# A change to a kernel

A Trainium2 kernel in Tile. Each change is traced through the code before it is run; then its result is given, and at the end why.

## The inputs

From the reference program:

~~~python
D_MODEL = 1024
BATCH = 1
SEQ = 1024
DEPTH = 1
DEC_BATCH = 1
DEC_SEQ = 64
PAST_LEN = 512
CHUNK = 64
RET_HEADS = 4
RET_DK = 128
RET_DV = 128
GLA_HEADS = 4
GLA_DK = 64
GLA_DV = 128
GLA_RANK = 16
GLA_TAU = 16.0
D_FF = 2816
CONV_W = 3
ROPE_BASE = 10000.0
EPS = 1e-6
RET_W = RET_HEADS * RET_DV
GLA_W = GLA_HEADS * GLA_DV
MIX_W = RET_W + GLA_W
IN_WIDTHS = (RET_HEADS * RET_DK, RET_HEADS * RET_DK, RET_W, RET_W,
             GLA_HEADS * GLA_DK, GLA_HEADS * GLA_DK, GLA_W, GLA_W, GLA_RANK)
D_IN = sum(IN_WIDTHS)
kernel_name = "hybrid_retention_gla_convffn_stream_step"
_drawn_inputs = setup_inputs
def setup_inputs(seed: int = 0) -> dict:
    key = jax.random.key(seed)
    ks = jax.random.split(key, 24)
    n = jax.random.normal
    f = jnp.float32
    return {
        "x_prompt": n(ks[0], (BATCH, SEQ, D_MODEL), f),
        "x_sample": n(ks[1], (DEC_BATCH, DEC_SEQ, D_MODEL), f),
        "c_prompt": n(ks[2], (BATCH, D_MODEL), f),
        "c_sample": n(ks[3], (DEC_BATCH, D_MODEL), f),
        "state_ret": 0.5 * n(ks[4], (DEPTH, DEC_BATCH, RET_HEADS, RET_DK, RET_DV), f),
        "state_gla": 0.5 * n(ks[5], (DEPTH, DEC_BATCH, GLA_HEADS, GLA_DK, GLA_DV), f),
        "cache_ffn_conv": n(ks[6], (DEPTH, DEC_BATCH, CONV_W - 1, D_FF), f),
        "w_ada": 0.3 * D_MODEL ** -0.5 * n(ks[7], (DEPTH, D_MODEL, 6 * D_MODEL), f),
        "b_ada": 0.02 * n(ks[8], (DEPTH, 6 * D_MODEL), f),
        "g_norm_mix": 1.0 + 0.05 * n(ks[9], (DEPTH, D_MODEL), f),
        "w_in": D_MODEL ** -0.5 * n(ks[10], (DEPTH, D_MODEL, D_IN), f),
        "w_a2": GLA_RANK ** -0.5 * n(ks[11], (DEPTH, GLA_RANK, GLA_HEADS * GLA_DK), f),
        "b_a2": 0.1 * n(ks[12], (DEPTH, GLA_HEADS * GLA_DK), f),
        "g_ret_norm": 1.0 + 0.05 * n(ks[13], (DEPTH, RET_W), f),
        "g_gla_norm": 1.0 + 0.05 * n(ks[14], (DEPTH, GLA_W), f),
        "w_out": MIX_W ** -0.5 * n(ks[15], (DEPTH, MIX_W, D_MODEL), f),
        "g_norm_ffn": 1.0 + 0.05 * n(ks[16], (DEPTH, D_MODEL), f),
        "w_ffn_in": D_MODEL ** -0.5 * n(ks[17], (DEPTH, D_MODEL, 2 * D_FF), f),
        "conv_w": 0.5 * n(ks[18], (DEPTH, CONV_W, D_FF), f),
        "conv_b": 0.02 * n(ks[19], (DEPTH, D_FF), f),
        "w_ffn_out": D_FF ** -0.5 * n(ks[20], (DEPTH, D_FF, D_MODEL), f),
        "g_final": 1.0 + 0.05 * n(ks[21], (D_MODEL,), f),
    }
def setup_inputs(seed=0):
    import zlib
    import numpy as np
    out = dict(_drawn_inputs(seed))
    spreads = {}
    factors = {'state_gla': 5.733,
     'cache_ffn_conv': 5.81,
     'g_ret_norm': 8.0,
     'g_gla_norm': 8.0,
     'conv_b': 34.574}
    for name, (base, spread) in spreads.items():
        noise = np.random.default_rng([zlib.crc32(name.encode()), seed]).standard_normal(out[name].shape)
        drawn = base * np.exp(spread * noise) if base else spread * noise
        out[name] = __import__('jax').numpy.asarray(drawn.astype(out[name].dtype))
    for name, factor in factors.items():
        out[name] = (out[name] * factor).astype(out[name].dtype)
    return out
~~~

## The kernel

This version passes the check below. Parts that the changes do not touch are left out, as marked.

~~~python
from contextlib import ExitStack
from functools import partial
from types import SimpleNamespace
import numpy as np
import concourse.bass as bass
import concourse.tile as tile
from concourse import mybir
from concourse.masks import make_identity
from concourse._compat import with_exitstack
F32 = mybir.dt.float32
F32R = mybir.dt.float32r
I32 = mybir.dt.int32
AF = mybir.ActivationFunctionType
ALU = mybir.AluOpType
PSUM = bass.MemoryType.PSUM
P = 128
# ... lines 17 to 20 left out
CW = 384
# ... lines 22 to 39 left out
KK_ON_VECTOR = (1, 3, 5)
# ... lines 41 to 68 left out
        self.flow, self.eng, self.rate, self.fixed = flow, eng, rate, fixed
# ... lines 70 to 82 left out
class Flow:
# ... lines 84 to 87 left out
    def start(self, gen, delay=0.0):
        s = [gen, self.t + delay, False, False]
        self.side.append(s)
# ... lines 91 to 113 left out
class Order:
    def __init__(self, slots, slack):
        self.ops, self.slack = [], slack
        self.bufs, self.got, self.freed = slots, {k: [] for k in slots}, {}
    def op(self, eng, cost, fn, deps=(), get=None, put=(), late=0.15, at=0.0):
        o = SimpleNamespace(eng=eng, cost=cost, fn=fn, deps=list(deps), get=get, put=put,
                            late=late, at=at, rank=0.0, end=None)
        self.ops.append(o)
        return o
    def emit(self):
# ... lines 124 to 142 left out
        while left:
# ... lines 144 to 149 left out
            if o.get:
                self.got[o.get[0]].append(o.get[1])
# ... lines 152 to 163 left out
):
    nc = tc.nc
    ctx.enter_context(tc.manual_schedule())
    flow = Flow()
    T = nc.tensor
    V = Engine(flow, nc.vector, 960.0, 0.08)
    S = Engine(flow, nc.scalar, 1200.0, 0.09)
    G = Engine(flow, nc.gpsimd, 470.0, 0.09)
# ... lines 172 to 181 left out
    def bank(pool=ps_mm, tag="mm"):
# ... lines 183 to 186 left out
    G.memset(ones, 1.0)
    def rows(ap):
        return ap.rearrange("(k p) -> k p", p=P)
    def mm(out, lhsT, rhs, start, stop, more=False):
        T.matmul(out, lhsT, rhs, start=start, stop=stop, skip_group_check=more)
        n = int(np.prod(rhs.shape[1:]))
        flow.t += max(n / 2400 + 0.0025, 0.108) if rhs.dtype == F32R else max(n / 600, 0.213)
    def tr(out, in_, n=P):
        T.transpose(out=out, in_=in_, identity=ident[0:n, 0:n])
        flow.t += 0.11
    def mm3(out, trip, first=True, last=True, tick=True):
        n = len(trip)
        for i, (sh, sl, mh, ml) in enumerate(trip):
            mm(out, sh, mh, first and i == 0, False)
            mm(out, sh, ml, False, False)
            mm(out, sl, mh, False, last and i == n - 1)
# ... lines 203 to 207 left out
    def ring_load(src, nk, ncol):
# ... lines 209 to 211 left out
        ring.append([False])
# ... lines 213 to 219 left out
    def plan(src, nk, ncol):
        units.append((src, nk, ncol))
    def load_unit():
        loaded.append((*ring_load(*units[len(loaded)]), flow.t))
    def split_unit():
# ... lines 225 to 229 left out
        S.copy(out=hi, in_=raw)
# ... lines 231 to 233 left out
        lows.append((low, flow.t + LOW_WAIT))
        split.append((hi, lo))
    def do_lows(force=False):
        while lows and (force or flow.t >= lows[0][1]):
            lows.pop(0)[0]()
# ... lines 239 to 245 left out
    flow.pump = pump
    def take(n=1):
        out = []
        for u in range(done[0], done[0] + n):
# ... lines 250 to 256 left out
            out.append(split[u])
# ... lines 258 to 265 left out
    def rsqrt_steps(v, n, tag, out, w=P):
        ii = smallp[0].tile([P, n], I32, tag=tag + "i", name=tag + "i", bufs=2)[0:w]
        V.tensor_scalar(out=ii, in0=v.bitcast(I32), scalar1=1, scalar2=None,
                        op0=ALU.logical_shift_right)
        yield
        jj = smallp[0].tile([P, n], I32, tag=tag + "j", name=tag + "j", bufs=2)[0:w]
        V.tensor_scalar(out=jj, in0=ii, scalar1=-1, scalar2=0x5F3759DF,
                        op0=ALU.mult, op1=ALU.add)
# ... lines 274 to 285 left out
        out.append(r)
# ... lines 287 to 299 left out
    def load_x(t):
# ... lines 301 to 303 left out
        else:
            G.memset(xt[SMP:P, :], 0.0)
            nc.sync.dma_start(out=xt[0:SMP, :], in_=x_sample[0])
    wt = {}
    def wa_load(which, q, half):
        wa = wt[which, q, half] = headp.tile([P, 4, 256], F32, tag="wa", name="wa", bufs=WA_BUFS)
        c0 = which * D + q * 256
        nc.sync.dma_start(out=wa, in_=w_ada[0, half * 512:half * 512 + 512, c0:c0 + 256]
# ... lines 312 to 316 left out
    at = 0
# ... lines 318 to 329 left out
    T.transpose(out=pv[:, 0:16], in_=cr, identity=ident[0:16, 0:16])
    S.activation(out=csil.rearrange("p k j -> p j k"),
                 in_=pv[:, 0:16].rearrange("p (j k) -> p j k", j=2), func=AF.Silu)
# ... lines 333 to 340 left out
        V.tensor_copy(out=v1, in_=pv[:, 0:NV1])
        V.tensor_scalar(out=bp1, in0=vec("bada", 0, 48), scalar1=1.0, scalar2=None, op0=ALU.add)
        V.tensor_scalar(out=ghalf, in0=vec("ggla", 0, 4), scalar1=0.5, scalar2=None, op0=ALU.mult)
# ... lines 344 to 368 left out
        S.activation(out=junk, in_=xs[c * 3 + j], func=AF.Square, accum_out=ssqs[c][:, j:j + 1])
    def norm_steps(c):
        vv = small.tile([P, 3], F32, tag="vv", name="vv", bufs=3)
        V.tensor_scalar(out=vv, in0=ssqs[c], scalar1=1.0 / D, scalar2=EPS, op0=ALU.mult,
                        op1=ALU.add)
# ... lines 374 to 384 left out
    S.copy(out=c4[:, :, 0:2], in_=csil)
    V.tensor_tensor(out=c4[:, :, 2:4], in0=csil, in1=c4[:, :, 0:2].bitcast(F32), op=ALU.subtract)
    fold = const.tile([4, 2], F32, name="fold")
    V.tensor_tensor(out=fold, in0=ident[0:4, 0:2], in1=ident[0:4, 2:4], op=ALU.add)
    def wa_hi(which, q, half):
        wa = wt[which, q, half]
        hi = headp.tile([P, 4, 256], F32R, tag="whi", name="whi", bufs=WH_BUFS)
        S.copy(out=hi, in_=wa)
        wt[which, q, half] = (hi, wa)
    def wa_lo(which, q, half):
        hi, wa = wt[which, q, half]
        lo = headp.tile([P, 4, 256], F32R, tag="wlo", name="wlo", bufs=WL_BUFS)
        V.tensor_tensor(out=lo, in0=wa, in1=hi.bitcast(F32), op=ALU.subtract)
        wt[which, q, half] = (hi, lo)
    def mod_mm(which, q, half, low):
        if half + low == 0:
            wt[which, q] = bank(ps_o, "o")
        pr = wt[which, q]
        hi, lo = wt[which, q, half]
        for i in range(4):
            kk = half * 4 + i
            if low:
                mm(pr[0:2, 0:256], c4[:, kk, 0:2], lo[:, i, :], False, kk == KD - 1)
            else:
                mm(pr[0:4, 0:256], c4[:, kk, :], hi[:, i, :], kk == 0, False)
    def mod_copy(which, q):
        sr = wt[which, q, "r"] = headp.tile([4, 256], F32, tag="rows", name="rows", bufs=1)
        S.copy(out=sr, in_=wt[which, q][0:4, 0:256])
    def mod_turn(which, q):
        sr = wt[which, q, "r"]
        pm = wt[which, q, "m"] = bank(ps_st, "st")
        for i in range(2):
            mm(pm[:, 2 * i:2 * i + 2], sr[:, i * P:(i + 1) * P], fold, True, True)
# ... lines 418 to 420 left out
    def accumulate(acc, w, kk, j):
        if kk == 0:
            V.tensor_scalar(out=acc, in0=w, scalar1=csil[:, kk, j:j + 1], scalar2=None,
                            op0=ALU.mult)
        else:
            V.scalar_tensor_tensor(out=acc, in0=w, scalar=csil[:, kk, j:j + 1], in1=acc,
                                   op0=ALU.mult, op1=ALU.add)
    def mod_loads(todo, out):
        for which, dst, q in todo:
            for kk in range(0, KD, 2):
                while not ring_free() or len(loaded) <= len(split) or len(out) > 1:
                    yield 0.3
                out.append((*ring_load(w_ada[0, kk * P:(kk + 2) * P, which * D + q * 512:
                                             which * D + q * 512 + 512], 2, 512), flow.t))
                yield 0.3
    def mod_piece(which, dst, q, loads):
        accs = [attn.tile([P, 512], F32, tag=f"acc{j}", name=f"acc{j}", bufs=1) for j in range(2)]
        for kk in range(0, KD, 2):
            while not loads or flow.t < loads[0][2] + 5.0:
                yield 0.3
            raw, used, _ = loads.pop(0)
            for i in range(2):
                for j in range(2):
                    while V.behind() > VECTOR_LIMIT or S.behind() > SCALAR_LIMIT:
                        yield 0.3
                    if j and phase[0] == "ret":
                        if kk + i == 0:
                            S.activation(out=accs[1], in_=raw[:, i, :], func=AF.Copy,
                                         scale=csil[:, 0, 1:2])
                        else:
                            pr = qkp.tile([P, 512], F32, tag="gt", name="prod", bufs=2)
                            S.activation(out=pr, in_=raw[:, i, :], func=AF.Copy,
                                         scale=csil[:, kk + i, 1:2])
                            G.tensor_tensor(out=accs[1], in0=accs[1], in1=pr, op=ALU.add)
                    else:
                        accumulate(accs[j], raw[:, i, :], kk + i, j)
# ... lines 457 to 461 left out
        sums = small.tile([P, 4, 2], F32, tag="msum", name="msum", bufs=2)
# ... lines 463 to 528 left out
        S.copy(out=h[c][k][0], in_=hw[c, k])
# ... lines 530 to 532 left out
    def make_h(c, k):
# ... lines 534 to 536 left out
        h_lo(c, k, G)
# ... lines 538 to 561 left out
    def ev_gla(p, name, scale):
        lst = qk[p, name] = []
        slots = qs if name == "q" else ks
        def f(c, w, ps):
            t = slots.get()
            if w < CW:
                G.memset(t[:, w:CW], 0.0)
            S.mul(out=t[:, 0:w], in_=ps[:, 0:w], mul=scale)
            lst.append(t)
        return f
    def gate_gla(m):
        def f(c, w, ps):
# ... lines 574 to 580 left out
            else:
                V.scalar_tensor_tensor(out=gt[:, 0:w], in0=gt[:, 0:w], scalar=1.0,
                                       in1=ps[:, 0:w], op0=ALU.add, op1=ALU.mult)
                G.tensor_tensor(out=mt[:, 0:w], in0=mt[:, 0:w], in1=gt[:, 0:w], op=ALU.mult)
# ... lines 585 to 595 left out
    def enter_gla():
        head_ctx.close()
        attn = attn_ctx.enter_context(tc.tile_pool(name="attn", bufs=3, reuse_waits="tile"))
        glap = gla_ctx.enter_context(tc.tile_pool(name="glap", bufs=3, reuse_waits="tile"))
        rga = glap.tile([P, KD, 16], F32, tag="rga", name="rga", bufs=1)
        nc.sync.dma_start(out=rga, in_=w_in[0, :, C_GA:C_GA + 16].rearrange("(k p) c -> p k c", p=P))
        wa2 = glap.tile([32, 256], F32, name="wa2", bufs=1)
        for i in range(2):
            nc.sync.dma_start(out=wa2[16 * i:16 * i + 16, :], in_=w_a2[0])
        tmask = glap.tile([P, 128 + 64 * len(LEVELS)], I32, name="tmask", bufs=1)
        nc.sync.dma_start(out=tmask, in_=t_mask)
        wga = glap.tile([P, KD, 32], F32R, tag="wga", name="wga", bufs=1)
        S.copy(out=wga[:, :, 0:16], in_=rga)
        V.tensor_tensor(out=wga[:, :, 16:32], in0=rga, in1=wga[:, :, 0:16].bitcast(F32),
                        op=ALU.subtract)
        return attn, glap, wga, wa2, tmask
# ... lines 612 to 620 left out
    def add_wa(which, q):
        for half in range(2):
            if (which, q) != (SC, 0):
                ld[which, q, half] = op("SP", 1.46, partial(wa_load, which, q, half),
                                         get=("wa", (which, q, half)))
    def add_unit():
# ... lines 627 to 629 left out
        ul[u] = op("Pool", 2.3, lambda: lows.pop(0)[0](G), [uh[u]] + ([ul[u - 1]] if u else []))
    def add_mod(which, q):
        prev = []
        for half in range(2):
            a = (which, q, half)
# ... lines 635 to 638 left out
            for low in range(2):
                prev = [op("PE", 0.44 if q else 0.86, partial(mod_mm, which, q, half, low),
                           [lo if low else hi] + prev, get=("o", (which, q)) if half + low == 0 else None,
# ... lines 642 to 649 left out
    def add_norm(c):
        sq = [op("ACT", 1.04, partial(norm_sum, c, j), [ld["x", c, j]] if c else [], late=DMA_LATE)
              for j in range(3)]
        steps = norm_steps(c)
        prev = sq
        for _ in range(12):
            prev = [op("DVE", 0.07, partial(next, steps, None), prev)]
        scl[c] = [op("DVE", 0.66, partial(norm_scale, c, j, V), prev) for j in range(3)]
    def add_h(c, k):
        t = op("PE", 0.33, partial(h_turn, c, k), scl[c], get=("sc", (c, k)))
        m = ("ACT", 0.56, S) if k % 2 else ("DVE", 0.6, V)
        a = op(*m[:2], partial(h_mod, c, k, m[2]), [t, sto[SC, k // 2], sto[SH, k // 2]],
               get=("hf", (c, k)), put=(("sc", (c, k)),))
        b = op("ACT", 0.42, partial(h_hi, c, k), [a])
        lov[c, k] = op("Pool", 0.95, partial(h_lo, c, k, G), [b], put=(("hf", (c, k)),))
    def add_first(k):
        for u in range(3):
            prev = [lov["f", u]] if k else []
            lov["f", u] = op("PE", 0.48, partial(first3, 0, b0, (k,), (u,)),
                             [lov[0, k], ul[u]] + prev)
    for which, q in LOADS:
        if which == "u":
            add_unit()
        elif which == "x":
            ld["x", 1, q] = op("SP", 1.46, partial(load_x, 3 + q))
        else:
            add_wa(which, q)
    vop = op("PE", 0.1, vec_turn, at=VEC_AT, get=("sc", "v"))
    vop = op("DVE", 0.4, vec_copy, [vop], put=(("sc", "v"),))
    add_mod(SC, 0)
    add_norm(0)
    add_mod(SH, 0)
    for q in range(4):
        add_h(0, 2 * q)
        add_h(0, 2 * q + 1)
        add_first(2 * q)
        add_first(2 * q + 1)
        if q == NORM1_AT:
            add_norm(1)
        if q == 3:
            for k in range(H_AHEAD):
                add_h(1, k)
        if q < 3:
            add_mod(SC, q + 1)
            add_mod(SH, q + 1)
    order.t = {"SP": LOADS_AT, "ACT": 4.1, "DVE": 4.0, "Pool": 2.0, "PE": 4.0}
    order.emit()
    for j in range(3):
        load_x(6 + j)
    for i in range(3):
        ev3[i](0, WID[0], b0[i])
    hs = [(c, k) for c in (1, 2) for k in range(KD)]
    for i in range(2 * KD):
        c, k = hs[i]
        if k == 0:
            banks = [bank() for _ in range(3)]
        if i + H_AHEAD < 2 * KD:
            make_h(*hs[i + H_AHEAD])
        first3(c, banks, (k,))
        if i == 0:
            for j in range(3):
                norm_sum(2, j)
        if i == 2:
            for _ in norm_steps(2):
                pass
            for j in range(3):
                norm_scale(2, j, S)
        if k == KD - 1:
            for m in range(3):
                ev3[m](c, WID[c], banks[m])
        if i == 2 * KD - H_AHEAD:
            attn, glap, wga, wa2, tmask = enter_gla()
    release(3)
    while len(loaded) < 5:
        load_unit()
    split_unit()
    split_unit()
    do_lows(True)
    vs = Slots(attn, [P, 3, 256], "v", 3)
    att = glap.tile([P, 3, 2, P], F32, name="att", bufs=1)
    G.memset(att, 0.0)
    qbd, sbd = [], []
    for i in range(QBD_BUFS):
        z = glap.tile([P, 3, 2, 64], F32, name=f"qbd{i}", bufs=1)
        G.memset(z, 0.0)
        qbd.append(z)
    for i in range(3):
        z = glap.tile([P, 2, P], F32, name=f"sbd{i}", bufs=1)
        G.memset(z, 0.0)
        sbd.append(z)
    ons = Slots(glap, [P, 3, 2, P], "on", 1)
    vts = {}
    def vproj(c0):
        u = take(2)
        vt = vts[c0] = []
        for c in range(NC3):
            v = vs.get()
            for j in range(3):
                ps = bank()
                trip = []
                for k in range(KD):
                    hi, lo = u[k // 4]
                    a = h[c][k]
                    sl = slice(j * P, (j + 1) * P)
                    trip.append((a[0][:, sl], a[1][:, sl], hi[:, k % 4, :], lo[:, k % 4, :]))
                mm3(ps[:, 0:256], trip)
                S.copy(out=v[:, j, :], in_=ps[:, 0:256])
                flow.tick()
            vt.append(v)
        release(2)
    ga, bt = [], [[], []]
    def decays():
        es, bs, due = [], [], []
        for p in range(2):
            for c in range(NC3):
                w = WID[c]
                px = bank(ps_sc, "sc")
                mm(px[:, 0:w], wa2[:, p * P:(p + 1) * P], ga[c][:, 0:w], True, True)
                e = attn.tile([P, CW], F32, tag=("t1", "t2")[p], name="e", bufs=3)
                b = glap.tile([P, CW], F32, tag="b", name="b", bufs=6)
                S.activation(out=e[:, 0:w], in_=px[:, 0:w], func=AF.Abs, bias=vec("ba2", p))
                V.tensor_scalar(out=b[:, 0:w], in0=px[:, 0:w], scalar1=vec("ba2", p), scalar2=0.0,
                                op0=ALU.add, op1=ALU.min)
                es.append(e)
                bs.append(b)
                yield 1.2
        for func, arg in ((AF.Exp, {"scale": -1.0}), (AF.Ln, {"bias": 1.0})):
            S.busy += TABLE_LOAD
            for i, (e, b) in enumerate(zip(es, bs)):
                w = WID[i % NC3]
                S.activation(out=e[:, 0:w], in_=e[:, 0:w], func=func, **arg)
                if func == AF.Ln:
                    if w < CW:
                        G.memset(b[:, w:CW], 0.0)
                    G.after(S)
                    G.tensor_tensor(out=b[:, 0:w], in0=b[:, 0:w], in1=e[:, 0:w], op=ALU.subtract)
                    due.append(G.busy)
        S.busy += TABLE_LOAD
        for p in range(2):
            for c in range(NC3):
                while flow.t < due[3 * p + c] - 1.0:
                    yield 0.3
                b = bs[3 * p + c]
                V.after(G)
                for j in range(3):
                    sl = slice(j * P, (j + 1) * P)
                    V.tensor_tensor_scan(out=b[:, sl], data0=ones.broadcast_to([P, P]),
                                         data1=b[:, sl], initial=0.0, op0=ALU.mult, op1=ALU.add)
                bt[p].append(b)
                due[3 * p + c] = V.busy
                yield 0.3
    def gla(p, c0):
        for hd in range(2):
            nc.sync.dma_start(out=sbd[2][hd * 64:hd * 64 + 64, hd, :],
                              in_=state_gla[0, 0, 2 * p + hd])
        ops = []
        for c in range(NC3):
            ops += [(c, o) for o in ("diag", 0, 1, 2, "kh", 3, "qe", 4, 5, 6)]
# ... lines 808 to 814 stand in the diff
            if o == "qe":
                qe = live[c, "qe"] = attn.tile([P, CW], F32, tag="qe", name="qe", bufs=2)
                S.activation(out=qe, in_=b, func=AF.Exp, scale=1.0 / GTAU)
                eL = live[c, "eL"] = small.tile([P, 3], F32, tag="eL", name="eL", bufs=2)
                S.activation(out=eL, in_=b3[:, :, P - 1], func=AF.Exp, scale=1.0 / GTAU)
            elif o == "kh":
                kh = live[c, "kh"] = attn.tile([P, CW], F32, tag="t1", name="kh", bufs=3)
                G.tensor_tensor(out=kh.rearrange("p (j t) -> p j t", t=P), in0=b3,
                                in1=b3[:, :, P - 1:P].broadcast_to([P, 3, P]), op=ALU.subtract)
                S.after(G)
                S.activation(out=kh, in_=kh, func=AF.Exp, scale=-1.0 / GTAU)
# ... lines 826 to 832 stand in the diff
                S.after(G)
                S.activation(out=dv[:, :, 0:cc], in_=dv[:, :, 0:cc], func=AF.Exp,
                             scale=-1.0 / GTAU)
                S.activation(out=dv[:, :, cc:2 * cc], in_=dv[:, :, cc:2 * cc], func=AF.Exp,
                             scale=1.0 / GTAU)
        def pre2(c, o):
            q, k = qk[p, "q"][c], qk[p, "k"][c]
            if isinstance(o, int):
                (V if o in KK_ON_VECTOR else G).after(S)
            if o == "qe":
                qe = live[c, "qe"]
                G.tensor_tensor(out=qe, in0=qe, in1=q, op=ALU.mult)
            elif o == "kh":
                kh = live[c, "kh"]
                V.tensor_tensor(out=kh, in0=kh, in1=k, op=ALU.mult)
# ... lines 848 to 855 stand in the diff
                d5 = dd.rearrange("p (j n two t) -> p j n two t", j=3, two=2, t=cc)
                for hd in range(2):
# ... lines 858 to 864 stand in the diff
        def fin(c, o):
            q, k = qk[p, "q"][c], qk[p, "k"][c]
            if o == "diag":
                for hd in range(2):
                    r = slice(hd * 64, hd * 64 + 64)
                    pd = bank(ps_sc, "sc")
                    for j in range(3):
                        sl = slice(j * P, (j + 1) * P)
                        mm(pd[:, sl], k[r, sl], q[r, sl], True, True)
                    V.copy_predicated(
                        out=att[:, :, hd, :],
                        mask=tmask[:, 0:P][:, None, :].broadcast_to([P, 3, P]),
                        data=pd[:, 0:CW].rearrange("p (j t) -> p j t", t=P))
            elif o == "kh":
                kh = live.pop((c, "kh"))
                pk = bank(ps_sc, "sc")
                for j in range(3):
                    tr(pk[:, j * P:(j + 1) * P], kh[:, j * P:(j + 1) * P])
                khT = live[c, "khT"] = attn.tile([P, CW], F32, tag="kT", name="khT", bufs=2)
# ... lines 884 to 893 stand in the diff
                V.copy_predicated(
                    out=ao[:, :, :, 1, :],
                    mask=tmask[:, mo:mo + 64].rearrange("p (n t) -> p n t", t=cc)[:, None, :, :]
                    .broadcast_to([P, 6, 64 // cc, cc]),
                    data=pl[:, 0:CW].rearrange("p (g n t) -> p g n t", g=6, t=cc))
            elif o != "qe":
                j = o[1]
                if j == 0:
                    live[c, "on"] = (ons.get(),
                                     small.tile([P, 6], F32, tag="gss", name="gss", bufs=2))
                on, ss = live[c, "on"]
                v, qe, khT, eL = vts[c0][c], live[c, "qe"], live[c, "khT"], live[c, "eL"]
                gi = c * 3 + j
                sst = cur["s"] if gi < 8 else sbd[2]
                sl = slice(j * P, (j + 1) * P)
                po = bank(ps_o, "o")
                pst = po[:, 256:512]
                if sst is not None:
                    mm(po[:, 0:256], qe[:, sl], sst.rearrange("p h e -> p (h e)"), True, False)
                for hd in range(2):
                    mm(po[:, hd * P:(hd + 1) * P], att[:, j, hd, :], v[:, j, hd * P:(hd + 1) * P],
                       sst is None, sst is None or hd == 1)
                mm(pst, khT[:, sl], v[:, j, :], True, True)
                ns = sbd[gi % 2]
                for hd in range(2):
                    r = slice(hd * 64, hd * 64 + 64)
                    if sst is None:
                        V.tensor_copy(out=ns[r, hd, :], in_=pst[r, hd * P:(hd + 1) * P])
                    else:
                        V.scalar_tensor_tensor(out=ns[r, hd, :], in0=sst[r, hd, :],
                                               scalar=eL[r, j:j + 1],
                                               in1=pst[r, hd * P:(hd + 1) * P], op0=ALU.mult,
                                               op1=ALU.add)
                S.copy(out=on[:, j, :, :], in_=po[:, 0:256])
                for hd in range(2):
                    junk = small.tile([P, P], mybir.dt.bfloat16, tag="junk", name="junk", bufs=2)
                    S.activation(out=junk, in_=on[:, j, hd, :], func=AF.Square,
                                 accum_out=ss[:, 2 * j + hd:2 * j + hd + 1])
                cur["s"] = ns
                if gi >= 7:
                    dst = o_gla_p if gi == 7 else o_gla_s
                    for hd in range(2):
                        nc.sync.dma_start(out=dst[0, 0, 2 * p + hd],
                                          in_=ns[hd * 64:hd * 64 + 64, hd, :])
                if j == 2:
                    vs.free()
                    tails_.append(flow.start(gla_tail(p, c, on, ss), 1.0))
        pres = [x for x in ops if not isinstance(x[1], tuple)]
        due, at = {}, 0
        while p == 0 and len(bt[0]) < DECAYS_FIRST:
            yield 0.3
        for c, o in ops:
            goal = len(pres)
            if (c, o) in pres:
                goal = min(goal, pres.index((c, o)) + LEVELS_AHEAD + 1)
            elif c < NC3 - 1:
                goal = pres.index((c + 1, "diag")) + OUT_AHEAD
            while at <= goal and at <= len(pres):
                if at < len(pres):
                    pc, po = pres[at]
                    while len(bt[p]) <= pc or len(qk[p, "q"]) <= pc or len(qk[p, "k"]) <= pc:
                        yield 0.5
                    while max(G.behind(), S.behind()) > LEVEL_LIMIT:
                        yield 0.2
                    pre1(pc, po)
                if at:
                    pre2(*pres[at - 1])
                    due[pres[at - 1]] = max(V.busy, G.busy, S.busy)
                at += 1
                yield LEVEL_STEP
            while isinstance(o, tuple) and len(vts.get(c0, ())) <= c:
                yield 0.5
            while flow.t < due.get((c, o), 0.0) + LEVEL_LATE:
                yield 0.2
            if isinstance(o, tuple):
                while V.behind() > OUT_LIMIT:
                    yield 0.2
            fin(c, o)
            yield OUT_STEP if isinstance(o, tuple) else 0.2
    tails_ = []
    def gla_tail(p, c, on, ss):
        w = WID[c]
        ms = small.tile([P, 6], F32, tag="ms", name="ms", bufs=2)
        V.tensor_scalar(out=ms, in0=ss, scalar1=1.0 / P, scalar2=EPS, op0=ALU.mult, op1=ALU.add)
# ... lines 978 to 988 left out
        for hd in range(2):
# ... lines 990 to 1003 left out
    for c in range(NC3):
        w = WID[c]
        ps = bank()
        for k in range(KD):
            mm(ps[0:32, 0:w], wga[:, k, :], h[c][k][0][:, 0:w], k == 0, False)
            mm(ps[0:16, 0:w], wga[:, k, 0:16], h[c][k][1][:, 0:w], False, k == KD - 1)
        gt = glap.tile([32, CW], F32, tag="ga", name="ga", bufs=3)
        S.copy(out=gt[:, 0:w], in_=ps[0:32, 0:w])
        ga.append(gt)
# ... lines 1013 to 1041 left out
    def ev_ret(hd, name):
        lst = qk[hd, "r" + name] = []
        slots = qs if name == "q" else ks
        def f(c, w, ps):
            s0 = c * CW
            t = slots.get()
            t1 = attn.tile([P, CW], F32, tag="t1", name="t1", bufs=3)
            t2 = attn.tile([P, CW], F32, tag="t2", name="t2", bufs=3)
            V.tensor_tensor(out=t1[:, 0:w], in0=ps[:, 0:w], in1=tcos[:, s0:s0 + w], op=ALU.mult)
            V.tensor_tensor(out=t2[0:64, 0:w], in0=ps[64:128, 0:w], in1=tsin[64:128, s0:s0 + w],
                            op=ALU.mult)
            V.tensor_tensor(out=t2[64:128, 0:w], in0=ps[0:64, 0:w], in1=tsin[0:64, s0:s0 + w],
                            op=ALU.mult)
            if w < CW:
                G.memset(t[:, w:CW], 0.0)
            G.tensor_tensor(out=t[:, 0:w], in0=t1[:, 0:w], in1=t2[:, 0:w], op=ALU.add)
            lst.append(t)
# ... lines 1059 to 1072 left out
    def ret(hd, c0, vo, last):
# ... lines 1074 to 1077 left out
        for c in range(NC3):
# ... lines 1079 to 1083 left out
            for j in range(3):
                sl = slice(j * P, (j + 1) * P)
                mm(psc[:, sl], k[:, sl], q[:, sl], True, True)
            att = attn.tile([P, 3, P], F32, tag="qe", name="ratt", bufs=2)
# ... lines 1088 to 1090 left out
            for j in range(3):
                sl = slice(j * P, (j + 1) * P)
                tr(pk[:, sl], k[:, sl])
            kz = attn.tile([P, CW], F32, tag="kT", name="kz", bufs=2)
# ... lines 1095 to 1109 left out
            for j in range(3):
                gi = c * 3 + j
                sl = slice(j * P, (j + 1) * P)
# ... lines 1113 to 1116 left out
                if sst is not None:
                    mm(po[:, P:2 * P], q[:, sl], sst, True, True)
                mm(po[:, 0:P], att[:, j, :], v[:, j, vo:vo + P], True, True)
                mm(pst, kz[:, sl], v[:, j, vo:vo + P], True, True)
# ... lines 1121 to 1142 left out
            tails_.append(flow.start(ret_tail(hd, c, on, mv), 1.0))
# ... lines 1144 to 1146 left out
        V.tensor_scalar(out=ve, in0=mv[:, :, 1], scalar1=EPS, scalar2=None, op0=ALU.add)
# ... lines 1148 to 1186 left out
    def split_mix(c):
        w = WID[c]
        for i, k in enumerate((4, 5, 6, 7, 0, 1, 2, 3)):
            mh, ml = act_pair()
            S.copy(out=mh[:, 0:w], in_=mix[c][k][:, 0:w])
            (V if i % 2 else G).tensor_tensor(out=ml[:, 0:w], in0=mix[c][k][:, 0:w],
# ... lines 1193 to 1228 left out
    V.tensor_tensor(out=fold64, in0=ident[:, 0:SMP], in1=ident[:, SMP:P], op=ALU.add)
# ... lines 1230 to 1240 left out
        V.tensor_tensor(out=out, in0=a, in1=b, op=ALU.subtract)
    def plus(out, a, b):
        V.tensor_tensor(out=out, in0=a, in1=b, op=ALU.add)
    def cut(hi, lo, src):
        S.copy(out=hi, in_=src)
        V.tensor_tensor(out=lo, in0=src, in1=hi.bitcast(F32), op=ALU.subtract)
# ... lines 1247 to 1250 left out
    def load_x(n):
# ... lines 1252 to 1257 left out
        cs = slice(m * P, (m + 1) * P)
# ... lines 1259 to 1261 left out
        if c == 2:
            G.memset(xt[SMP:P, 2, :], 0.0)
# ... lines 1264 to 1286 left out
    def norm2(c, sqs):
        pn = pair("dA") if c < 2 else pair("dX")
        vv = fw.tile([P, 3], F32, tag="vv", name="vv", bufs=2)
        for j in range(3):
            mm(pn[:, 0, j:j + 1], sqs[:, j * P:(j + 1) * P], ones, True, True)
        V.tensor_scalar(out=vv, in0=pn[:, 0, 0:3], scalar1=1.0 / D, scalar2=EPS, op0=ALU.mult,
                        op1=ALU.add)
        rstd = rsqrt(vv, 3, "n")
        yield 2.5
        for j in range(3):
            mm(pn[:, 1, j * P:(j + 1) * P], rstd[:, j:j + 1].broadcast_to([P, P]), ident, True,
               True)
        for k in range(KD):
# ... lines 1300 to 1306 left out
            elif k == 3:
                sums_b(1, 2 * CW - HT, HT, G)
# ... lines 1309 to 1319 left out
    raws, sums, combos, freed = {}, {}, {}, set()
# ... lines 1321 to 1352 left out
        sums[q, n] = True
# ... lines 1354 to 1384 left out
    for c in range(NC3):
        w = WID[c]
        sqs = wo.tile([P, CW], F32, tag="sqs", name="sqs", bufs=2)
        if w < CW:
            G.memset(sqs[:, w:CW], 0.0)
        for n, m in enumerate(M_ORDER[c]):
# ... lines 1391 to 1394 left out
            if 0 < i < NC3 * KD - 3:
                xr.append(load_x(i + 3))
# ... lines 1397 to 1434 left out
        if c < 2:
            n2.append(flow.start(norm2(c, sqs), 3.0))
    flow.drain(*n2)
    flow.pump = lambda: None
# ... lines 1439 to 1446 left out
    def dst(q, n, half):
        o = 2 if q % 2 == 0 else 0
        return abt[q, n][:, o + half * HT:o + half * HT + HT]
    def view(ap):
        return ap.rearrange("p (b t) -> p b t", b=2)
    def conv(q, n):
        f = q // 2 + KF * n
        ab = abt[q, n]
        def first():
            cv = cvt[q // 2, n] = ab_tile("cv")
            G.tensor_copy(out=tails[:, 0, :, f], in_=ab[:, SEQ:SEQ + 2])
            G.tensor_copy(out=tails[:, 1, :, f], in_=ab[:, T2:T2 + 2])
# ... lines 1459 to 1474 left out
    def gate(q, n):
# ... lines 1476 to 1485 left out
        small_lo.append(lo)
    def y_sums(q):
# ... lines 1488 to 1491 left out
        def one():
            while small_lo:
                small_lo.pop(0)()
# ... lines 1495 to 1498 left out
        def two():
# ... lines 1500 to 1506 left out
        aux.extend([("D", one, 1.4), ("D", two, 1.4)])
    def run_aux(budget):
        while aux:
# ... lines 1510 to 1512 left out
            aux.pop(0)
# ... lines 1514 to 1517 left out
    def product(q, p, k0=0, k1=4):
# ... lines 1519 to 1524 left out
        for k in range(k0, k1):
            for a, b in ((0, 0), (0, 1), (1, 0)):
                for c in range(2):
                    mm(o[:, c, 0:HQ], t[:, a, k, :], x[:, b, k, c * HQ:(c + 1) * HQ],
                       first and k == 0 and a + b == 0, k == 3 and a == 1, not first)
    def evict_in(q, p):
        if p == 1:
            for n in range(2):
                abt[q, n] = ab_tile("ab" if q % 2 else "ab0")
                if q % 2 == 0:
                    G.memset(abt[q, n][:, 0:2], 0.0)
# ... lines 1536 to 1581 left out
        S.copy(out=cw, in_=pv[:, 0, 0:88])
        S.copy(out=ch, in_=pv[:, 0, 88:132])
# ... lines 1584 to 1589 left out
        V.tensor_tensor(out=et, in0=w1, in1=c1, op=ALU.mult)
# ... lines 1591 to 1632 left out
    V.tensor_scalar(out=negG, in0=G2[:, :, 0], scalar1=-1.0, scalar2=None, op0=ALU.mult)
# ... lines 1634 to 1749 left out
    def prep_out(n):
        st = osteps[n]
        kind, p = st[:2]
        if kind == "M":
            i = st[2]
            c, y = main_slots(n)
            w = rw.pop(n) if p == 7 else C1[:, i]
            cut(c[:, 0], c[:, 1], w)
            cut(y[:, 0], y[:, 1], ry.pop(n))
        elif kind == "A":
            u, i, k = st[2:]
            c = oc[n] = wp.tile([P, 2, 2, 256], F32R, tag="hi", name="hi", bufs=3)
            cs = slice(u * 256, u * 256 + 256)
            if p == 5:
                w = C2[:, i:i + k, cs]
            elif p == 4:
                t, v = rw.pop(n)
# ... lines 1767 to 1769 left out
            else:
                w = rw.pop(n)[:, 0:k]
# ... lines 1772 to 1783 left out
    def prep_b():
# ... lines 1785 to 1790 left out
        cut(t[:, 0], t[:, 1], rb.pop(b_order[n]))
# ... lines 1792 to 1794 left out
    def add_to(k, half, src, sign=1, a=0, b=512):
        o, src = x3[k][half][:, a:b], src[:, a:b]
        V.scalar_tensor_tensor(out=o, in0=src, scalar=G2[:, k, 0:1] if sign > 0 else
                               negG[:, k:k + 1], in1=o, op0=ALU.mult, op1=ALU.add)
# ... lines 1799 to 1802 left out
    def triple(o, w, wl, y, first, last, more):
        mm(o, w, y[:, 0], first, False, more)
        mm(o, w, y[:, 1], False, False, more)
        mm(o, wl, y[:, 0], False, last, more)
    def sample_mm(o, f, hi, lo, first, last, more):
        if first:
            mm(o, spart(f), hi, True, False, more)
        mm(o[0:SMP], spart(f)[:, 0:SMP], lo, False, False, more)
        if not first:
            mm(o, spart(f), hi, False, last, more)
    def finish(pts, w, nj, ssq, dst_of):
        vv = fw.tile([P, 4], F32, tag="vv4", name="vv4", bufs=2)[0:w, 0:nj]
        V.scalar_tensor_tensor(out=vv, in0=ssq[0:w, 0:nj, 0], scalar=EPS, in1=ssq[0:w, 0:nj, 1],
                               op0=ALU.add, op1=ALU.add)
# ... lines 1817 to 1828 left out
        S.activation(out=junk[0:pt.shape[0]], in_=pt, func=AF.Square, scale=D ** -0.5,
                     accum_out=ssq)
    def half_of(b):
        return lambda t: t[:, b * 512:b * 512 + 512]
    def final_sample(srs):
        po = sm()
        for m in range(KD):
            mm(po[:, m * SMP:(m + 1) * SMP], srs[m // 4][:, (m % 4) * P:(m % 4 + 1) * P], fold64,
# ... lines 1837 to 1845 left out
        for b in range(2):
# ... lines 1847 to 1850 left out
            pts.append((pt[0:SMP], half_of(b), None))
        yield 2.5
        yield from finish([pts], SMP, 1, ssq, lambda j: y_sample[0])
    def final_first():
        for g in range(2):
            ssq = fw.tile([P, 4, 2], F32, tag="ssq", name="ssq", bufs=2)
            pts = []
            for j in range(2):
                pts.append([])
                for b in range(2):
# ... lines 1861 to 1865 left out
                    pts[j].append((pt, half_of(b), None))
# ... lines 1867 to 1893 left out
    def late_gain(j):
        yt = wp.tile([P, D], F32, tag="raw" if j < 3 else "lo", name="yt", bufs=3)
        yts.append(yt)
        pt, cols = late[j][0]
        V.tensor_tensor(out=cols(yt), in0=pt, in1=cols(gbc), op=ALU.mult)
# ... lines 1899 to 1901 left out
        V.scalar_tensor_tensor(out=vv, in0=ss[:, :, 0], scalar=EPS, in1=ss[:, :, 1], op0=ALU.add,
                               op1=ALU.add)
# ... lines 1904 to 1913 left out
    for n, st in enumerate(osteps):
# ... lines 1915 to 1945 left out
        c = oc[n - 3] if kind == "B" and st[5] == 1 else oc.pop(n) if kind != "B" else oc[n]
        if kind == "M":
# ... lines 1948 to 1952 left out
            y = oy.pop(n)
            for m in range(4):
                ms = slice(m * P, (m + 1) * P)
# ... lines 1956 to 1960 left out
            if i == KF - 1:
                for m in range(4):
                    if p == 1:
                        lazy.append((m, m, 0, mn[m]))
                    elif p == 6:
                        lazy.append((m, m, 1, mn[m]))
                    else:
                        lazy.append((m, 4 + m, 0, mn[m]))
                if p == 7:
                    lazy += [(m, m, 1, mn[m], -1) for m in range(4)]
        elif kind == "A":
# ... lines 1972 to 1980 left out
            for m in range(2):
                ms = slice(m * P, (m + 1) * P)
# ... lines 1983 to 1985 left out
            for j in range(k):
                f, l = i + j == 0, i + j == KF - 1
                cs = slice(u * 256, u * 256 + 256)
# ... lines 1989 to 1996 left out
            oy.pop(n, None)
            if i + k == KF:
# ... lines 1999 to 2008 left out
                if u and p in (2, 4):
                    sr = fw.tile([P, 512], F32, tag="ws", name="sr", bufs=2)
                    S.copy(out=sr, in_=sb)
                    srs.append(sr)
# ... lines 2013 to 2027 left out
        for _ in range(2 if len(lazy) > 4 or n > len(osteps) - 11 else 1):
            if lazy:
                add_to(*lazy.pop(0)[1:])
# ... lines 2031 to 2048 left out
def _tables():
# ... lines 2050 to 2053 left out
    cos, sin = np.cos(ang).T, np.sin(ang).T
# ... lines 2055 to 2065 left out
    for c in LEVELS:
        j = np.arange(64)
        t = (j // c) * 2 * c + c + j % c
        masks.append((i[:, None] // (2 * c) == t[None, :] // (2 * c)) & (i[:, None] % (2 * c) < c))
    return {
        "t_cos": np.ascontiguousarray(t_cos), "t_sin": np.ascontiguousarray(t_sin),
        "t_dec": (dec * sc).astype(f), "t_xi": np.ascontiguousarray(xi.T).astype(f),
# ... lines 2073 to 2081 left out
def kernel(**inputs):
# ... lines 2083 to 2087 left out
    for name in _INS + _TAB:
        a = np.ascontiguousarray(inputs[name] if name in _INS else tabs[name])
        arrays[f"in_{name}_dram"] = a
        args.append(nc.dram_tensor(f"in_{name}_dram", a.shape, mybir.dt.from_np(a.dtype),
                                   kind="ExternalInput").ap())
    for i, shape in enumerate(_OUTS):
        args.append(nc.dram_tensor(f"out_{i}_dram", shape, F32, kind="ExternalOutput").ap())
# ... lines 2095 to 2098 left out
~~~

## The check

Each version is built for the chip and then run in the instruction-level simulator with its race detector on. The run must end, and the outputs must be finite and agree with the reference within bounds. A version can fail by a data race, a semaphore race, a deadlock, NaN or inf, wrong values, a read of memory that it has not written, or a refusal by the build. The simulator fills memory that was never written with NaN and refuses most reads of bytes that still belong to an earlier tile. Tile gives a tile its slot at its first write; tiles of one tag take their slots in the order in which the code first writes them, while other ready work may be reordered; a deadlock over slots is found when the kernel is built. The race detector takes semaphore waits and drains, with what follows from them, as order. Queue order serves between TensorE's matmuls and transposes, except in the row-tile case below; on another engine it does not order a compute instruction's write after an earlier compute instruction's read, whatever the distance. It also counts as data races, when nothing orders them, two engines on one PSUM bank and 32-partition quadrant, reads included; two matmuls from different row tiles of one tiling mode into one bank and quadrant; and two Pool instructions in which different Q7 cores both read or both write the same 16 partitions, the cores being counted from each operand's start partition. A wait on an engine's compute instruction covers its earlier compute instructions. Most reads of SBUF or PSUM bytes last written under another tensor's name are refused, padding included.

## Change 1, to the kernel above

~~~diff
--- before.py
+++ after.py
@@ -808,7 +808,7 @@
             ops += [(c, ("out", j)) for j in range(3)]
         live = {}
         cur = {"s": None}
-        lev = [0]
+        lev = [0, 0]
         def pre1(c, o):
             b = bt[p][c]
             b3 = b.rearrange("p (j t) -> p j t", t=P)
@@ -826,7 +826,9 @@
             elif isinstance(o, int):
                 cc = LEVELS[o]
                 bv = b.rearrange("p (n t) -> p n t", t=2 * cc)
-                dd = live[c, "d", o] = attn.tile([P, CW], F32, tag="t1", name="dd", bufs=3)
+                dd = live[c, "d", o] = attn.tile([P, CW], F32, tag=("t1", "t2")[lev[1] % 2],
+                                                 name="dd", bufs=3)
+                lev[1] += 1
                 dv = dd.rearrange("p (n t) -> p n t", t=2 * cc)
                 G.tensor_tensor(out=dv, in0=bv, in1=bv[:, :, cc - 1:cc]
                                 .broadcast_to([P, CW // (2 * cc), 2 * cc]), op=ALU.subtract)
@@ -848,8 +850,10 @@
             elif isinstance(o, int):
                 cc = LEVELS[o]
                 dd = live.pop((c, "d", o))
-                kk = attn.tile([P, CW], F32, tag="t2", name="kk", bufs=3)
-                (V if o in KK_ON_VECTOR else G).tensor_tensor(out=kk, in0=k, in1=dd, op=ALU.mult)
+                def half(x, i):
+                    return x.rearrange("p (n two t) -> p n two t", two=2, t=cc)[:, :, i, :]
+                (V if o in KK_ON_VECTOR else G).tensor_tensor(
+                    out=half(dd, 0), in0=half(k, 0), in1=half(dd, 0), op=ALU.mult)
                 z = qbd[lev[0] % QBD_BUFS]
                 lev[0] += 1
                 qv = q.rearrange("p (j n two t) -> p j n two t", j=3, two=2, t=cc)
@@ -858,7 +862,7 @@
                     r = slice(hd * 64, hd * 64 + 64)
                     V.tensor_tensor(out=z[r, :, hd, :].rearrange("p j (n t) -> p j n t", t=cc),
                                     in0=qv[r, :, :, 1, :], in1=d5[r, :, :, 1, :], op=ALU.mult)
-                live[c, "z", o] = (kk, z)
+                live[c, "z", o] = (dd, z)
                 if o == 6:
                     qs.free()
                     ks.free()
@@ -884,10 +888,10 @@
                 S.copy(out=khT, in_=pk[:, 0:CW])
             elif isinstance(o, int):
                 cc = LEVELS[o]
-                kk, z = live.pop((c, "z", o))
+                dd, z = live.pop((c, "z", o))
                 pl = bank(ps_sc, "sc")
                 for j in range(3):
-                    mm(pl[:, j * P:(j + 1) * P], kk[:, j * P:(j + 1) * P],
+                    mm(pl[:, j * P:(j + 1) * P], dd[:, j * P:(j + 1) * P],
                        z[:, j, :, :].rearrange("p h t -> p (h t)"), True, True)
                 ao = att.rearrange("p j h (n two t) -> p (j h) n two t", two=2, t=cc)
                 mo = 128 + 64 * o
~~~

### Trace

1. The hunks, in order.
 - `lev = [0, 0]` adds a second counter, local to one `gla(p, c0)` call.
 - `pre1`: the level tile `dd` ([P, 384] F32) takes tag `t1` or `t2` by the parity of `lev[1]`. Before, it was always `t1`. Both tags have `bufs=3`.
 - `pre2`: the separate tile `kk` (tag `t2`) goes. The product with `k` is written into the first halves of `dd`, by V or G.
 - `pre2`: `live[c, "z", o]` now holds `(dd, z)`.
 - `fin`: the level matmuls take `dd` as the stationary operand, into the same `ps_sc` bank `pl`.

2. Written bytes of `dd`. G writes all of `dd` through `dv` with the subtraction. S then rewrites `dv[:, :, 0:cc]` and `dv[:, :, cc:2 * cc]`. For cc=64 there are 3 groups of 128 columns, for cc=32 6 groups of 64, and for cc=1 192 groups of 2. Each time the two halves cover 384 columns. The new multiply rewrites only the half with `two`=0. Every column that PE reads was therefore written under the name `dd`, including the columns that `kk` used to supply.

3. Shapes and operands of the new multiply. `half(x, i)` gives [P, 384/(2cc), cc]: [128, 3, 64] for cc=64 and [128, 192, 1] for cc=1. The three operands have equal shapes and all start at partition 0. All lie in SBUF in F32, which both V and G may access. `k` is a [P, CW] tile, and `ev_gla` zeroes its columns w to CW when w is short. Input and output name identical addresses element for element, so no element is read after a different one overwrote it. The local `cc` is set before `half` is called. Nothing here is illegal.

4. Do the values survive the missing product in the second halves? Previously the stationary columns with `two`=1 held k times exp; now they hold the exp alone. Stationary column i becomes row i of `pl`. The mask built in `_tables` requires `i[:, None] % (2 * c) < c`, so it is false for every row whose column lies in a second half. Example cc=64: rows 64 to 127 are masked out. Example cc=1: the odd rows are. `V.copy_predicated` leaves `att` alone there. Rows with `two`=0 hold the same product as before.

5. Could an unmasked or masked value overflow? `b` is a running sum of terms at most 0, so it does not increase. In the first half `b - b[cc-1]` is at least 0 and the scale is -1/GTAU. In the second half the difference is at most 0 and the scale is +1/GTAU. Both exps stay at or below 1. The garbage rows are finite sums of q times numbers of at most 1, so no inf or NaN arises.

6. Ordering inside `pre2`. V or G writes half 0 of `dd`; V then reads `d5[r, :, :, 1, :]`, which is half 1 in the same split, since 128 is a multiple of 2cc. The byte sets are disjoint, so G writing and V reading at once is no conflict. If dependency tracking were coarser than bytes, it could only add a wait of V on G, which points backwards in the code. G or V needs S's half-0 exp; that is a tracked read after write.

7. Ordering into PE. The matmuls now read half 0 (last written by V or G) and half 1 (last written by S). The S write of half 1 is a tracked access of the same tile, as is the multiply, so Tile emits the waits. The next owner of the slot must follow the release, which depends on all accessors, V's `d5` reads and PE's matmuls among them. `z` is handled as before through `lev[0]`, and `lev[1]` does not disturb it.

8. Slots are the serious question. `manual_schedule` fixes the code's order on each engine, so a first write needing a slot whose last reader is emitted later could deadlock. `dd` now lives from `pre1` to `fin`. LEVELS_AHEAD and OUT_AHEAD are in left-out lines; the old code bounds them. Before `fin` of pres item i, `pre2` has reached i+LEVELS_AHEAD and `pre1` one further. The old `kk` tiles needed at most 3 in that window.

9. The order of pres is diag,0,1,2,kh,3,qe,4,5,6. No four levels are adjacent, so a window of 4 items holds at most 3 levels, while 0,1,2,kh,3 would need 4 `kk`. Hence LEVELS_AHEAD is likely at most 3, and the new `dd` window is then at most 5 items. (0,1,2,kh,3): four `dd`, two per tag, plus `kh` in `t1`, is 3 in `t1`. (kh,3,qe,4,5): three `dd`, at most 2 in `t1`, plus `kh`, is 3. (4,5,6,diag,0) and (3,qe,4,5,6): 2 per tag. No window exceeds 3. Frees follow allocation order, because `fin` runs in the ops order, so even a rotating allocator fits.

10. The out phase. After `fin` of level 6, `pre1` may reach diag+OUT_AHEAD. Old `kk` likely limits OUT_AHEAD to 5: the items diag,0,1,2,kh,3 give two `dd` per tag plus `kh`, 3 in `t1`. It fits. A later chunk's windows behave alike, since the parity runs on: 7 levels per chunk, 21 in all, and any two consecutive levels alternate.

11. Other users of the tags. The decay tiles `e` fill `t1` (p=0) and `t2` (p=1), but their last readers, the G subtractions, are all emitted before the first `bt[p].append(b)`. `pre1` waits for `len(bt[p]) > pc`, so they are past. `ev_ret` takes one `t1` and one `t2` and finishes with both in a single call. If it can fall between steps of `gla`, the old code likely had to leave a `t2` slot free, so `kk` was at most 2: a window of 2 items when full levels are adjacent. The new window is then 3 items: (0,1,2) gives at most 2 in a tag, (1,2,kh) and (2,kh,3) give 2 in `t1`. With an OUT_AHEAD of 3, diag,0,1,2 gives at most 2. One slot remains.

12. What this leaves open: the scheduling between `gla`, `ev_ret` and the tails is in left-out lines, and the half-sized V and G costs shift the emission times. An interleaving that was clear of full `t2` only by timing could now meet a full `t1`. The printed lines show no such meeting.

13. Space and PSUM. Both tags keep size [P, 384] F32 and three buffers, so nothing grows. `pl` and its bank are used unchanged.

14. Forecast: the riskiest new access is the longer life of `dd` in `t1` beside `kh`. It closes on the alternation `("t1", "t2")[lev[1] % 2]` with `bufs=3`, which holds the count at 3 or less. The unmultiplied halves close on the mask's `% (2 * c) < c`. A pass is expected, with a slot deadlock as the remaining risk.

Verdict before the run: it passes the check (chance of passing: 82 in 100).

### Result

The version passed the check. It also gave the right result on a Trainium2 chip.

## Why change 1 passed

A near version failed with a data race:

~~~text
PsumBankConflict: PSUM bank conflict (core 0): PE WRITE(sc_1481) and the earlier PE WRITE(sc_1481) both use PSUM bank 4, partitions 0-31, and nothing orders them: the earlier instruction is PE instruction #693 and engine PE is only synchronized with PE instructions through #683. PSUM collision: two Tensor Engine matmuls from different row tiles (stationary operands at SBUF partitions 0 and 64, tiling mode 64x128) write the same PSUM bank quadrant (partitions 0-127 and 0-127) without ordering. The PE array runs different row tiles of one tiling mode concurrently; on trn2 this is NRT error 1004 (PSUM_COLLISION) at 4 or more fp32 columns per matmul and silently wrong sums at 1-2 columns.
[cut]
~~~

From that version to this one:

~~~diff
--- before.py
+++ after.py
@@ -731,5 +731,7 @@
     qbd, sbd = [], []
     for i in range(QBD_BUFS):
-        qbd.append(glap.tile([P, 3, 64], F32, name=f"qbd{i}", bufs=1))
+        z = glap.tile([P, 3, 2, 64], F32, name=f"qbd{i}", bufs=1)
+        G.memset(z, 0.0)
+        qbd.append(z)
     for i in range(3):
         z = glap.tile([P, 2, P], F32, name=f"sbd{i}", bufs=1)
@@ -855,6 +857,10 @@
                 z = qbd[lev[0] % QBD_BUFS]
                 lev[0] += 1
-                V.tensor_tensor(out=z.rearrange("p j (n t) -> p (j n) t", t=cc), in0=half(q, 1),
-                                in1=half(dd, 1), op=ALU.mult)
+                qv = q.rearrange("p (j n two t) -> p j n two t", j=3, two=2, t=cc)
+                d5 = dd.rearrange("p (j n two t) -> p j n two t", j=3, two=2, t=cc)
+                for hd in range(2):
+                    r = slice(hd * 64, hd * 64 + 64)
+                    V.tensor_tensor(out=z[r, :, hd, :].rearrange("p j (n t) -> p j n t", t=cc),
+                                    in0=qv[r, :, :, 1, :], in1=d5[r, :, :, 1, :], op=ALU.mult)
                 live[c, "z", o] = (dd, z)
                 if o == 6:
@@ -886,9 +892,6 @@
                 pl = bank(ps_sc, "sc")
                 for j in range(3):
-                    for hd in range(2):
-                        r = slice(hd * 64, hd * 64 + 64)
-                        T.matmul(pl[:, j * P + hd * 64:j * P + hd * 64 + 64],
-                                 dd[r, j * P:(j + 1) * P], z[r, j, :], start=True, stop=True)
-                        flow.t += 0.107
+                    mm(pl[:, j * P:(j + 1) * P], dd[:, j * P:(j + 1) * P],
+                       z[:, j, :, :].rearrange("p h t -> p (h t)"), True, True)
                 ao = att.rearrange("p j h (n two t) -> p (j h) n two t", two=2, t=cc)
                 mo = 128 + 64 * o
~~~

The level product stays right because each level matmul covers all 128 partitions. `mm(pl[:, j * P:(j + 1) * P], dd[:, j * P:(j + 1) * P], ...)` is not split by head. The heads are kept apart by `z`, a [P, 3, 2, 64] tile cleared once by `G.memset(z, 0.0)`. Each head writes only `z[r, :, hd, :]`, so the other head's 64 rows meet zeros.

The near version instead took `dd[r, ...]` and `z[r, j, :]` per head, with both results in one `pl` bank. Its message reports two PE writes to one `sc` tile from stationary partitions 0 and 64, mode 64x128. In the printed code only the `hd` 0 and 1 level matmuls write one `sc` tile from both start partitions, and the repair replaces exactly those. The deciding rule, in the message and in the Trainium skill's PSUM page, is that different row tiles of one tiling mode may not write one bank and quadrant unordered. Separate column ranges do not help. The `diag` branch also splits by head, but it calls `bank(ps_sc, "sc")` inside the `hd` loop.

The change's own risk is the unmultiplied half of `dd`. The level mask requires `i[:, None] % (2 * c) < c`, so `copy_predicated` ignores those rows. The exps are at most 1, so they are finite, and zeros in `z` cancel them across heads. `("t1", "t2")[lev[1] % 2]` spreads the longer-lived `dd` over two tags.

The trace in hindsight. The forecast was right. Steps 4 and 5 decided the values: unmultiplied columns become masked rows and stay finite. Steps 8 to 11 decided the slots. The recount agrees: under the bound step 9 derives, a window of five items holds at most four `dd`, two per tag, and `kh` makes three in `t1`.

Steps 8 to 12 rest on left-out values of LEVELS_AHEAD and OUT_AHEAD, bounded only through the old code, and on an assumed meaning of `manual_schedule`. The result settles the doubt of step 12 for this build: no slot deadlock arose.

The trace left a gap. Step 13 calls the bank use unchanged but does not examine row tiles or why `z` carries zero blocks, which is what the near version's failure concerns.

To carry over. When a level product is built in place and its matmul operand changes, check that unmultiplied columns reach only masked rows and stay finite, and that the longer-lived tile fits its tags. Where such a matmul is split by head at partitions 0 and 64, check that the two row tiles do not share a PSUM bank and quadrant unordered.
